# A change to a kernel

A Trainium2 kernel in Tile. Each change is traced through the code before it is run; then its result is given, and at the end why.

## The inputs

From the reference program:

~~~python
D_MODEL = 1024
BATCH = 1
SEQ = 512
DEPTH = 1
CTX_LEN = 256
GRID_W = 64
EPS = 1e-6
HG_HEADS = 4
HG_DK = 128
HG_DV = 128
HG_KDIM = HG_HEADS * HG_DK
HG_WIDTH = HG_HEADS * HG_DV
CHUNK = 32
HY_WIDTH = 512
HY_SHORT = 3
HY_EMB = 33
HY_FILTER_HIDDEN = 64
HY_FILTER_SCALE = 0.05
HY_DECAY_TARGET = 1e-2
HY_FAST_PCT = 0.3
HY_SLOW_PCT = 1.5
SPLIT_POINTS = (HG_KDIM, 2 * HG_KDIM, 3 * HG_KDIM, 3 * HG_KDIM + HG_WIDTH,
                3 * HG_KDIM + 2 * HG_WIDTH, 3 * HG_KDIM + 2 * HG_WIDTH + 3 * HY_WIDTH)
IN_WIDTH = 3 * HG_KDIM + 2 * HG_WIDTH + 3 * HY_WIDTH + 2 * D_MODEL
N_GROUPS = 4
EXPERTS_PER_GROUP = 8
TOP_K = 2
D_EXPERT = 512
kernel_name = "hybrid_hgrn2_hyena_hmoe_dit_block"
F32 = jnp.float32
~~~

The reference program's inputs, by name, type and shape:

~~~text
x: float32 [1, 512, 1024]
c: float32 [1, 1024]
ctx: float32 [1, 256, 1024]
c_ctx: float32 [1024]
ada_w: float32 [1, 1024, 6144]
ada_b: float32 [1, 6144]
norm1_g: float32 [1, 1024]
norm2_g: float32 [1, 1024]
w_in: float32 [1, 1024, 6144]
hgrn_lb: float32 [2, 2, 512]
hgrn_norm_g: float32 [1, 128]
hy_conv_w: float32 [1, 3, 1536]
hy_conv_b: float32 [1, 1536]
hy_filt_w1: float32 [1, 33, 64]
hy_filt_b1: float32 [1, 64]
hy_filt_freq1: float32 [1, 64]
hy_filt_w2: float32 [1, 64, 64]
hy_filt_b2: float32 [1, 64]
hy_filt_freq2: float32 [1, 64]
hy_filt_w3: float32 [1, 64, 1024]
hy_d: float32 [1, 512]
w_proj_a: float32 [1, 512, 1024]
w_proj_b: float32 [1, 512, 1024]
w_out: float32 [1, 1024, 1024]
moe_router_g_w: float32 [1, 1024, 4]
moe_router_g_b: float32 [1, 4]
moe_router_e_w: float32 [1, 4, 1024, 8]
moe_router_e_b: float32 [1, 4, 8]
moe_w_gate: float32 [1, 4, 8, 1024, 512]
moe_w_up: float32 [1, 4, 8, 1024, 512]
moe_w_down: float32 [1, 4, 8, 512, 1024]
final_norm_g: float32 [1024]
~~~

## The kernel

This version passes the check below. Parts that the changes do not touch are left out, as marked.

~~~python
import math
from contextlib import ExitStack
from itertools import chain, islice
import concourse.bass as bass
import concourse.tile as tile
from concourse import mybir
from concourse.bass import ds
from concourse._compat import with_exitstack
F32 = mybir.dt.float32
F32R = mybir.dt.float32r
BF = mybir.dt.bfloat16
I32 = mybir.dt.int32
AF = mybir.ActivationFunctionType
OP = mybir.AluOpType
AX = mybir.AxisListType
P = 128
T = 512
NT = 4
TC = 256
D = 1024
KD = 8
EPS = 1e-6
NE = 32
CAP = 64
NEXTRA = 20
NA = 19
NB = 23
NJ = 14
NU = 3
N8 = 10
FIX = 4
# ... lines 32 to 34 left out
ORD = (7, 0, 3, 2, 4, 5, 1, 6)
LEAD = 4
EV = (2, 3, 1, 2, 2, 2, 2, 3)
R3 = 4
R4 = 2
LAG = 4
AHEAD = 2
ADA = 2
NV = 5
NW = 12
PART = (slice(0, 512), slice(512, 768), slice(768, 1024))
PN = (0, 2)
UK = 7
YP = 0
VB_ = (8, 6, 7, 9, 5)
NL = 2
UNITS = ((0, 2, 64), (2, 2, 64), (16, 4, 32), (4, 1, 128), (6, 2, 64), (8, 2, 64), (10, 2, 64), (20, 4, 32),
         (5, 1, 128), (12, 2, 64), (24, 4, 32), (14, 2, 64), (28, 4, 32))
PLAN = (26, 28, 36, 38, 44, 54, 57, 62, 76, 80, 84, 94, 112)
TWO_PI_HI = 6.28125
TWO_PI_LO = 2.0 * math.pi - 6.28125
MAGIC = 12582912.0
C_ID, C_MF, C_MD, C_ONE, C_TRI, C_TOK, C_WT, C_I32, C_HALF, C_WG, C_N = 0, 128, 256, 288, 416, 544, 548, 580, 612, 614, 618
C_TIE, C_ADJ, C_E = 0, 32, 64
@with_exitstack
def kernel_body(ctx: ExitStack, tc: tile.TileContext, a, out, dbg=None):
    nc = tc.nc
    V, G = nc.vector, nc.gpsimd
    dbg = dbg or {}
    PSUM = bass.MemoryType.PSUM
    NOSYNC = mybir.DependencyInfo(mybir.DependencyClass.NoSync, mybir.DependencyReason.DATA)
    def dump(name, tile_ap, idx=None):
        if name in dbg:
            dst = dbg[name] if idx is None else dbg[name][idx]
            nc.sync.dma_start(dst, tile_ap)
    const = ctx.enter_context(tc.tile_pool(name="const", bufs=1))
    dram = ctx.enter_context(tc.tile_pool(name="dram", bufs=1, space=bass.MemoryType.DRAM))
    pp = ctx.enter_context(tc.tile_pool(name="pp", bufs=1, space=PSUM))
    base = ctx.enter_context(tc.tile_pool(name="base", bufs=1))
    mid = ctx.enter_context(tc.tile_pool(name="mid", bufs=1))
    front = ExitStack()
    fp = front.enter_context(tc.tile_pool(name="front", bufs=1))
    def ps_mm(shape=(P, 512)):
        return pp.tile(list(shape), F32, name="ps_mm", tag="mm", bufs=4)
    def ps_t(shape=(P, 512)):
        return pp.tile(list(shape), F32, name="ps_t", tag="t", bufs=4)
    def th(name, shape=(P, 512), dt=F32):
        return fp.tile(list(shape), dt, name=name, tag="h", bufs=NB)
    def tj(name, shape=(P, 512), dt=F32):
        return fp.tile(list(shape), dt, name=name, tag="j", bufs=NJ)
    def ts(name, shape=(P, 512), dt=F32):
        return fp.tile(list(shape), dt, name=name, tag="s", bufs=3)
    def ta(name, shape=(P, 2, 512), dt=F32):
        return mid.tile(list(shape), dt, name=name, tag="a", bufs=NA)
    def unit(name, shape, dt=F32):
        return base.tile(list(shape), dt, name=name, tag="w8", bufs=NU)
    gate, users = [None], []
    def act(o, i, f, **kw):
        r = nc.scalar.activation(o, i, f, **kw)
        if f not in (AF.Copy, AF.Identity, AF.Square):
            users.append(r)
            if gate[0] is not None:
                tc.add_manual_dep(r.ins, gate[0].ins.name, NOSYNC, reason="activation table")
        return r
    def act_set(name):
        p = nc.scalar.preload_act_table_set(name)
        for r in users:
            tc.add_manual_dep(p.ins, r.ins.name, NOSYNC, reason="activation table")
        users.clear()
        gate[0] = p
    EXPLN, SIGM, SILU = "natural_log_exp_and_others", "sigmoid_and_others", "silu_and_others"
    def mm(o, l, r, start=True, stop=True):
        nc.tensor.matmul(o, l, r, start=start, stop=stop)
    def mm3(o, l, r, start, stop):
        mm(o, l[1], r[0], start, False)
        mm(o, l[0], r[1], False, False)
        mm(o, l[0], r[0], False, stop)
    def split(view, shape):
        hi = fp.tile(list(shape), F32R, name="wh", tag="wh", bufs=2)
        lo = fp.tile(list(shape), F32R, name="wl", tag="wl", bufs=2)
        act(hi, view, AF.Copy)
        V.tensor_sub(lo, view, hi)
        return hi, lo
    def later(r):
        return tc.keep_in_program_order(r)
    cst = const.tile([P, C_N], F32, name="cst")
# ... lines 121 to 125 left out
    cT = const.tile([P, 2, KD], F32, name="cT")
    pfr = th("pfr", (4, 64))
    for j, n in enumerate(("hy_filt_b1", "hy_filt_freq1", "hy_filt_b2", "hy_filt_freq2")):
        nc.scalar.dma_start(pfr[j:j + 1], a[n])
    nc.scalar.dma_start(cT[:, 0, :], a["c"][0].rearrange("(p k) -> p k", k=KD))
# ... lines 131 to 136 left out
    eps_t = const.tile([P, 1], F32, name="eps_t")
# ... lines 138 to 156 left out
    zero = const.tile([P, 512], BF, name="zero")
    V.memset(zero, 0.0)
    def warm(n):
        p = ps_t()
        for i in range(n):
            mm(p, zero[:, 0:P], zero)
    pf = const.tile([P, 4], F32, name="pf")
    prm = const.tile([P, P], F32, name="prm", tag="prm")
    def cw(w, n):
        return prm[:, w * 12 + n:w * 12 + n + 1]
    def cb(n):
        return prm[:, 36 + n:37 + n]
    def hyd(n):
        return prm[:, 48 + n:49 + n]
    ng = prm[:, 68:69]
    xs_d = dram.tile([T, D], F32, name="xs_d")
    mrow_d = dram.tile([4, D], F32, name="mrow_d")
    ada_v = a["ada_w"][0].rearrange("(p k) n -> p k n", k=KD)
    w_in_v = a["w_in"][0].rearrange("(k p) n -> p k n", p=P)
    def columns2(c0, c1):
        w = unit("wi", (P, 2, KD, P))
        nc.sync.dma_start(w[:, 0], w_in_v[:, :, c0:c0 + P])
        nc.sync.dma_start(w[:, 1], w_in_v[:, :, c1:c1 + P])
        return w[:, 0], w[:, 1]
    def columns(c0):
        w = unit("wi", (P, KD, 256))
        nc.sync.dma_start(w, w_in_v[:, :, c0:c0 + 256])
        return w[:, :, 0:P], w[:, :, P:2 * P]
# ... lines 185 to 212 left out
    def ada_row(k):
        for j in range(4):
            mm(pada[32 * j:32 * j + 32], ccs[:, k, :], aws[k][j], k == 0, k == KD - 1)
# ... lines 216 to 225 left out
    ccs = const.tile([P, KD, 32], F32, name="ccs")
# ... lines 227 to 230 left out
    def sin_layer(ps, b, f, nm):
        x = tj(nm + "a", (P, 256))
        V.tensor_scalar(x, ps, pf[:, b:b + 1], pf[:, f:f + 1], op0=OP.add, op1=OP.mult)
        n = tj(nm + "n", (P, 256))
        V.tensor_scalar(n, x, 1.0 / (2.0 * math.pi), MAGIC, op0=OP.mult, op1=OP.add)
        V.tensor_scalar(n, n, MAGIC, None, op0=OP.subtract)
        V.scalar_tensor_tensor(x, n, -TWO_PI_HI, x, op0=OP.mult, op1=OP.add)
        V.scalar_tensor_tensor(x, n, -TWO_PI_LO, x, op0=OP.mult, op1=OP.add)
        V.tensor_scalar(x, x, 3.1415925, -3.1415925, op0=OP.min, op1=OP.max)
        s = tj(nm + "s", (P, 256))
        act(s, x, AF.Sin)
        return s
# ... lines 243 to 250 left out
    def rstd_of(x, nm, junk, n=D):
        ss = const.tile([P, 1], F32, name=nm + "s", tag="st", bufs=8)
        act(junk, x, AF.Square, accum_out=ss)
        act(ss, ss, AF.Ln, scale=1.0 / n, bias=eps_t)
        r = const.tile([P, 1], F32, name=nm + "r", tag="st", bufs=8)
        act(r, ss, AF.Exp, scale=-0.5)
        return r
    hp, hm, xn = [None] * 4, [None] * 4, []
    def filters(m):
        ph = []
        for j in range(2):
            for h in range(2):
                r = slice(64 * h, 64 * h + 64)
                ph.append(ps_t())
                mm(ph[-1], h2f[r, m * P:(m + 1) * P], w3[j][r])
        for h in range(2):
            for j, (dst, nm) in enumerate(((hp, "hp"), (hm, "hm"))):
                dst[m + 2 * h] = tj(f"{nm}{m + 2 * h}")
                V.tensor_mul(dst[m + 2 * h], ph[2 * j + h], dec[m + 2 * h])
    def placed(i):
        x, p = xts[i], ps_t()
        mm(p, rowp[:, 1, i * P:(i + 1) * P], rowp[:, 0])
        V.tensor_add(x[:, 0:512], x[:, 0:512], p)
        G.tensor_add(x[:, 512:1024], x[:, 512:1024], cpos)
    def normed(i):
        r = rstd_of(xts[i], "x", th("junk", (P, D), BF))
        xn.append(ta("xn", (P, D)))
        V.tensor_scalar(xn[i], xts[i], r, None, op0=OP.mult)
# ... lines 279 to 304 left out
    def dft(b, srcs, new, tabs):
        r = []
        for _ in dft_steps(b, srcs, srcs, new, r, tabs=tabs):
            pass
        return r
    def new_a():
        t = ta("spec")
        return t[:, 0], t[:, 1]
# ... lines 313 to 342 left out
    VLO = (0, 2, 4, 6)
    def turned(k, pool):
        p = pool()
        for i in range(NT):
            nc.tensor.transpose(p[:, i * P:(i + 1) * P], xn[i][:, k * P:(k + 1) * P], ident)
        return p
    for i, x in enumerate(xts):
        nc.sync.dma_start(xs_d[i * P:(i + 1) * P, :], x)
    pre = [turned(k, ps_mm) for k in range(3)]
# ... lines 352 to 359 left out
    gc = const.tile([P, 2, KD], F32, name="gc", tag="gc")
    sc = const.tile([P, 2, KD], F32, name="sc")
    def by_k(x):
        return x.rearrange("p (j k) -> p k j", k=4)
    def shift_scale(j):
        V.tensor_add(by_k(sc[:, j]), pc[:, :, 0, :, j], by_k(prm[:, 81:89]))
        V.tensor_add(by_k(gc[:, j]), pc[:, :, 1, :, j], by_k(prm[:, 89:97]))
        V.scalar_tensor_tensor(gc[:, j], gc[:, j], 1.0, prm[:, 73:81], op0=OP.add, op1=OP.mult)
# ... lines 368 to 371 left out
    ws = [[fp.tile([P, KD, P], F32R, name=n, tag=n, bufs=2) for n in ("wh", "wl")] for w in firsts]
    pair = [ps_mm() for w in ws]
    def high(j):
        act(ws[j][0], firsts[j], AF.Copy)
    def low(j, eng):
        eng.tensor_sub(ws[j][1], firsts[j], ws[j][0])
    def partial(j, k):
        hi, lo = ws[j]
        mm3(pair[j], (hi[:, k], lo[:, k]), (hT[k][:, 0], hT[k][:, 1]), k == 0, k == KD - 1)
    raw = []
    def ready(k):
        if k + 5 < KD:
            pre.append(turned(k + 5, (ps_t, ps_mm, ps_t)[k]))
        raw.append(ts("hraw"))
        g, s = gc[:, 0, k:k + 1], sc[:, 0, k:k + 1]
        V.tensor_scalar(raw[k], pre[k], g, s, op0=OP.mult, op1=OP.add)
        hT.append(ta("hT", dt=F32R))
        act(hT[k][:, 0], pre[k], AF.Identity, scale=g, bias=s)
    def rest(k):
        (V if k in VLO else G).tensor_sub(hT[k][:, 1], raw[k], hT[k][:, 0])
# ... lines 392 to 395 left out
    for k in range(KD):
        if k + 1 < KD:
            ready(k + 1)
        else:
            for _ in ks[1]:
                pass
        rest(k)
        if k == 1:
# ... lines 404 to 409 left out
    def parts_of(w):
        return split(w, (P, KD, P))
    def times_x(w, more=None, at=0):
        p = ps_mm()
        for k in range(KD):
            if k == at and more is not None:
                more()
            mm3(p, (w[0][:, k], w[1][:, k]), (hT[k][:, 0], hT[k][:, 1]), k == 0, k == KD - 1)
        return p
    def times_ctx(w):
        q = ps_mm((P, TC))
        for k in range(KD):
            mm3(q, (w[0][:, k], w[1][:, k]), (hcT[k // 2][:, k % 2, 0], hcT[k // 2][:, k % 2, 1]), k == 0, k == KD - 1)
        return q
    def proj(w):
        return times_x(parts_of(w))
    def conv3(u, p, n):
        act(u, p, AF.Identity, scale=cw(1, n), bias=cb(n))
        V.scalar_tensor_tensor(u[:, 1:T], p[:, 0:T - 1], cw(0, n), u[:, 1:T], op0=OP.mult, op1=OP.add)
        V.scalar_tensor_tensor(u[:, 0:T - 1], p[:, 1:T], cw(2, n), u[:, 0:T - 1], op0=OP.mult, op1=OP.add)
    hcT = []
    def norm_ctx():
# ... lines 432 to 439 left out
        for kk in range(KD // 2):
            p = ps_t((P, 2, TC))
            h = th("hraw", (P, 2, TC))
            for k2 in range(2):
                k = 2 * kk + k2
                for i, x in enumerate(cts):
                    nc.tensor.transpose(p[:, k2, i * P:(i + 1) * P], x[:, k * P:(k + 1) * P], ident)
            for k2 in range(2):
# ... lines 448 to 454 left out
    def weights():
        for j in range(1, 4):
            yield from columns2(2560 + P * j, 3072 + P * j)
        for j in range(0, 4, 2):
            yield from columns(3584 + P * j)
        for h in range(4):
            yield from columns2(512 + P * h, 1024 + P * h)
            yield from columns2(1536 + P * h, P * h)
        for c in range(2):
            yield from columns(2048 + 256 * c)
# ... lines 465 to 469 left out
    def evac(n, p):
        if n < 8:
            j = n // 2
            if n % 2 == 0:
                conv3(u[j], p, j)
            else:
                x1 = tj("x1")
                conv3(x1, p, 4 + j)
                G.tensor_mul(u[j], u[j], x1)
        else:
            conv3(x0[n - 8], p, n)
    def in_parts(x, new, eng, shape=(P, 512)):
        hi, lo = new("hi", shape, F32R), new("lo", shape, F32R)
        act(hi, x, AF.Copy)
        eng.tensor_sub(lo, x, hi)
        return hi, lo
# ... lines 486 to 490 left out
    def advance(n):
        nonlocal last
        p = times_x(seq.pop(0))
        seq.append(parts_of(next(wsrc)))
        evac(n - 1, last)
        last = p
# ... lines 497 to 504 left out
    def turned_u():
        for m in range(4):
            par, aa = divmod(m, 2)
            p = ps_t()
            for j in range(4):
                nc.tensor.transpose(p[:, j * P:(j + 1) * P], u[j][:, 256 * aa + par:256 * aa + 256:2], ident)
            x, lo = th("uth", dt=F32R), tj("utl", dt=F32R)
            act(x, p, AF.Copy)
            V.tensor_sub(lo, p, x)
            ut.append((x, lo))
    last = times_x(seq.pop(0), turned_u, UK)
    seq.append(parts_of(next(wsrc)))
    Y = []
    def product(b, r):
        re0, re1, s0, s1 = r
        kr0, kr1, ks0, ks1 = kf[b]
        pr = []
        for re, s, kr, ks in ((re0, s0, kr0, ks0), (re1, s1, kr1, ks1)):
            t = tj("yt")
# ... lines 524 to 529 left out
            V.tensor_add(re, re, s)
            pr.append((yr, re))
            yield
        (yr0, ys0), (yr1, ys1) = pr
        A, B, C, Dd = (th(f"Y{n}{b}") for n in range(4))
        V.tensor_add(A, yr0, yr1)
# ... lines 536 to 538 left out
        yield
        Y.append([in_parts(x, (th, tj)[b], (G, G, V, V)[n] if YP else V) for n, x in enumerate((A, B, C, Dd))])
        yield
    def new_j():
        return tj("dx"), tj("dy")
    def project():
        p = times_x(seq.pop(0))
        seq.append(parts_of(next(wsrc)))
        return p
# ... lines 548 to 570 left out
    Z, ZC, VB, VC, Q, S = {}, {}, {}, {}, {}, {}
    def gate_of(h, d, w):
        p, q = times_x(w), times_ctx(w)
        if d == 0:
            ZC[h] = tj("zc", (P, 2, TC))
        Z[d, h] = tj("z")
        act(Z[d, h], p, AF.Copy)
        V.tensor_copy(ZC[h][:, d], q)
# ... lines 579 to 605 left out
    lbc = const.tile([P, 3, 8], F32, name="lbc")
    mx = const.tile([P, 8], F32, name="lbm")
    V.tensor_max(mx, prm[:, 52:60], prm[:, 60:68])
    e01 = const.tile([P, 2, 8], F32, name="lbe")
# ... lines 610 to 616 left out
    def lb(d, h):
        return lbc[:, 0, d * 4 + h:d * 4 + h + 1]
    def oml(d, h):
        return lbc[:, 1, d * 4 + h:d * 4 + h + 1]
    smask = fp.tile([P, T + 32], F32, name="smask")
# ... lines 622 to 624 left out
    def steps_x(w, p):
        for k in range(KD):
            mm3(p, (w[0][:, k], w[1][:, k]), (hT[k][:, 0], hT[k][:, 1]), k == 0, k == KD - 1)
            yield 2
    def steps_ctx(w, q):
        for k in range(KD):
            mm3(q, (w[0][:, k], w[1][:, k]), (hcT[k // 2][:, k % 2, 0], hcT[k // 2][:, k % 2, 1]), k == 0, k == KD - 1)
            yield 1
    def following():
        seq.extend(parts_of(w) for w in [next(wsrc, None)] if w is not None)
# ... lines 635 to 662 left out
    def gate_steps(h, d):
        w, p, q = seq.pop(0), ps_mm(), ps_mm((P, TC))
        yield from steps_x(w, p)
        Z[d, h] = tj("z")
        act(Z[d, h], p, AF.Copy)
        yield from steps_ctx(w, q)
        following()
        if d == 0:
            ZC[h] = tj("zc", (P, 2, TC))
        V.tensor_copy(ZC[h][:, d], q)
    gr = []
    def readout_gates():
        for n in range(4):
            w, p = seq.pop(0), ps_mm()
            yield from steps_x(w, p)
            following()
            x = tj("g")
            act(x, p, AF.Copy)
            gr.append(x)
# ... lines 682 to 696 left out
    at = fp.tile([P, 4, P], F32, name="at", tag="at")
    atd = fp.tile([P, 4, 32], F32, name="atd")
# ... lines 699 to 727 left out
    def r4(x):
        return x.rearrange("p (b l c) -> p b l c", l=4, c=32)
    def r16(x):
        return x.rearrange("p (j c) -> p j c", c=32)
    def gla(d, h, lf):
# ... lines 733 to 745 left out
        E = const.tile([P, 4, 4], F32, name="E", tag="E", bufs=2)
# ... lines 747 to 757 left out
        F = const.tile([P, 4, 16], F32, name="F", tag="F", bufs=2)
# ... lines 759 to 778 left out
        KU = th("KU")
# ... lines 780 to 790 left out
        pk = ps_t((P, 3, P))
        for n, b in enumerate(bs):
            nc.tensor.transpose(pk[:, n], KU[:, b * P:(b + 1) * P], ident)
        kut = th("kut")[:, 0:384].rearrange("p (b c) -> p b c", c=P)
        act(kut, pk, AF.Copy)
        yield
        pu = ps_t((P, 3, P))
        for n, b in enumerate(bs):
            mm(pu[:, n], kut[:, n], VB[h][:, b])
        s = S[d, h]
        for n, b in enumerate(bs):
            nb = b + 1 if d == 0 else b - 1
            V.scalar_tensor_tensor(s[:, nb], s[:, b], F[:, b, 8:9], pu[:, n], op0=OP.mult, op1=OP.add)
# ... lines 804 to 827 left out
        for i in range(4):
            pr = slice(32 * i, 32 * i + 32)
            if d == 0:
                V.tensor_mul(at[pr, :, 32 * i:], ps[pr, :, 32 * i:],
                             maskf[pr, 32 * i:][:, None, :].to_broadcast([32, 4, P - 32 * i]))
            else:
                if i > 0:
                    V.tensor_copy(at[pr, :, 0:32 * i], ps[pr, :, 0:32 * i])
                x = at[pr, :, 32 * i:32 * i + 32]
                V.tensor_add(x, x, atd[pr])
    def core(h, sgc, sg):
        cs = [ctx_state(d, h, sgc[:, d]) for d in range(2)]
# ... lines 840 to 843 left out
        for _ in range(2):
# ... lines 845 to 871 left out
    def readout(h):
        ot, sq = late.pop(0)
        act(sq, sq, AF.Ln, bias=eps_t)
        act(sq, sq, AF.Exp, scale=-0.5)
        V.tensor_mul(ot, ot, sq)
        O[h] = ot
    O, late = {}, []
    def fill(h):
        yield from value_query(h)
        if h < 3:
            for d in range(2):
                yield from gate_steps(h + 1, d)
        else:
            yield from readout_gates()
    PLACES = PLAN
    at_, pos = [], 0
    for h in range(4):
        r = sig_head(h)
        c = core(h, *r)
        for n, x in enumerate(PLACES):
            at_.append((pos + x, h, c))
        next(c)
        for n, cost in enumerate(fill(h)):
            pos += cost
            if (h, n) == (0, KD):
# ... lines 897 to 903 left out
        _, hh, c = at_.pop(0)
# ... lines 905 to 909 left out
    def branch_cols(j, c0):
        w = unit("wp", (P, 4, 512))
        nc.sync.dma_start(w, wp_v[j][:, :, c0:c0 + 512])
        return [w[:, :, i * P:(i + 1) * P] for i in range(4)]
    def times_y(w, y):
        p = ps_mm()
        for k in range(4):
            mm3(p, (w[0][:, k], w[1][:, k]), y[k], k == 0, k == 3)
        return p
    ada = dict(n=0, loads=[], full=[])
    def ada_load():
        n = ada["n"]
        ada["n"] += 1
        if n < 2 * KD:
            c0 = 2048 + 2048 * (n // KD)
            ws = [th("ada") for j in range(4)]
            for j in range(4):
                nc.sync.dma_start(ws[j], ada_v[:, n % KD, c0 + j * 512:c0 + (j + 1) * 512])
            ada["loads"].append((n, ws))
# ... lines 929 to 955 left out
    def halves(hi, lo, w):
        act(hi, w, AF.Copy)
        V.tensor_sub(lo, w, hi)
        return hi, lo
    def gates():
        wg, wb = {}, {}
        def gate_cols(j, n):
            if j < 2:
                wg[j, n] = columns((5120, 4096)[j] + n * P)
# ... lines 965 to 986 left out
    def advance(f, y=None):
        p = f(seq.pop(0)) if y is None else f(seq.pop(0), y)
        seq.extend(w for w in [next(gsrc, None)] if w is not None)
        return p
# ... lines 991 to 1012 left out
    def out_raw(kk, hf):
        w = unit("wo", (P, 4, 512))
        nc.sync.dma_start(w, w_out_v[:, 4 * kk:4 * kk + 4, hf * 512:(hf + 1) * 512])
        return w
    def row(m, tile_):
        return nc.gpsimd.dma_start(tile_, mrow_d[m:m + 1, :].to_broadcast([P, D]))
# ... lines 1019 to 1022 left out
    c0 = const.tile([P, 36], F32, name="c0")
    nc.sync.dma_start(c0[:, 0:4], a["moe_router_g_b"].to_broadcast([P, 4]))
    nc.sync.dma_start(c0[:, 4:36], a["moe_router_e_b"].rearrange("o g e -> o (g e)").to_broadcast([P, 32]))
    L = const.tile([P, NT, 36], F32, name="L")
    ss = const.tile([P, 2, NT], F32, name="ss")
    mk = const.tile([P, 3, KD], F32, name="mk")
    mp = const.tile([P, 3, KD], F32, name="mp")
# ... lines 1030 to 1056 left out
    def mixed(n):
        hl = ta("mix", dt=F32R)
        act(hl[:, 0], es[n], AF.Copy)
        V.tensor_sub(hl[:, 1], es[n], hl[:, 0])
        mix.append((hl[:, 0], hl[:, 1]))
    def parts_wo0():
        for k in range(4):
            wo0.append(halves(th("woh", dt=F32R), th("wol", dt=F32R), wr0[:, k]))
# ... lines 1065 to 1109 left out
    def steps(g, n=KD):
        for i in range(n):
            next(g)
# ... lines 1113 to 1135 left out
    def next_wo1():
        k = len(wo1)
        if k < 6:
            hl = tj("woh", dt=F32R), tj("wol", dt=F32R)
        else:
            hl = fp.tile([P, 2, 512], F32R, name="wo", tag=("wh", "wl")[k - 6], bufs=2)
            hl = hl[:, 0], hl[:, 1]
        w = raw1[k // 4][:, k % 4]
        G.tensor_mul(w, w, gt1[1])
        wo1.append(halves(*hl, w))
    def beside(o, r):
        steps(o, 4)
        next(r)
        steps(o, 2)
        next(r)
        steps(o, 2)
# ... lines 1152 to 1161 left out
    def fetch_a(u, e, half):
        w = [ta("ew", (P, 2, 512)) for i in range(2)]
        for i in range(2):
            nc.sync.dma_start(w[i], wsrc[u][e][:, 4 * half + 2 * i:4 * half + 2 * i + 2])
        return [w[i // 2][:, i % 2] for i in range(4)]
    AA = const.tile([P, 2, NT, NE], BF, name="AA", tag="prm")
    A, A1 = AA[:, 0], AA[:, 1]
    gm = const.tile([P, NT], F32, name="gm", tag="gc")
    m8 = const.tile([P, NT, 8], F32, name="m8", tag="F", bufs=2)
    rs = fp.tile([P, 512], F32, name="rs", tag="at")
# ... lines 1172 to 1218 left out
    def slots(i):
        t = rs[:, 384 + 4 * i:388 + 4 * i]
        V.scalar_tensor_tensor(t, pq[:, i, 0:4], 1.0, A[:, i, 0:4], op0=OP.add, op1=OP.mult)
        yield
        V.tensor_tensor(oh0[i // 2][:, i % 2], io[:, None, :].to_broadcast([P, 4, CAP]),
                        t[:, :, None].to_broadcast([P, 4, CAP]), op=OP.is_equal)
        yield
    hh2 = []
    def finish(i):
        yield from router(i, 1)
        r = const.tile([P, 1], F32, name="r2", tag="st", bufs=8)
# ... lines 1230 to 1261 left out
    def run(n):
        for i in range(n):
            k = rest.pop(0)
            if isinstance(k, int):
                steps(g[k], 1)
            else:
                pre(*k)
# ... lines 1269 to 1273 left out
    for _ in ro[0]:
# ... lines 1275 to 1282 left out
    def pre(i, ks=range(0, KD, 2)):
        for k in ks:
            for j in range(2):
                for part in (1, 0):
                    mm(pg[k // 2][:, j], hh2[i][part][:, k + j], oh0[i // 2][:, i % 2], i == 0 and part == 1 and j == 0,
                       i == NT - 1 and part == 0 and j == 1)
# ... lines 1289 to 1318 left out
    r32 = const.tile([P, 2, NT, NE], F32, name="r32", tag="zero")
# ... lines 1320 to 1324 left out
    stream = ctx.enter_context(tc.tile_pool(name="stream", bufs=1, reuse_waits="tile"))
    streamb = ctx.enter_context(tc.tile_pool(name="streamb", bufs=1, reuse_waits="tile"))
    post = ctx.enter_context(tc.tile_pool(name="post", bufs=1, reuse_waits="tile"))
    def pt_(name, shape, tag=None, bufs=1, dt=F32):
        return post.tile(list(shape), dt, name=name, tag=tag or name, bufs=bufs)
    def unit2(name, shape, n):
        if n < NV:
            return stream.tile(list(shape), F32, name=name, tag="va", bufs=NV)
        if n in firstb:
            return firstb.pop(n)
        return streamb.tile(list(shape), F32, name=name, tag=f"vb{n}", bufs=1)
    firstb = {}
    for n in VB_:
        firstb[n] = streamb.tile([P, 4, 512], F32, name="ew", tag=f"vb{n}", bufs=1)
# ... lines 1339 to 1345 left out
    def rt(name, shape, dt=F32):
        return pt_(name, [P] + list(shape), dt=dt)
    def one_hot(pl, us):
        oh = pt_("oh", (P, NT, 4, P), "oh", 1, F32R)
        for m, (s0, n, cap) in enumerate(us):
            V.tensor_tensor(oh[:, :, m, 0:n * cap].rearrange("p i (a b) -> p i a b", b=cap),
                            iota[:, None, None, 0:cap].to_broadcast([P, NT, n, cap]),
                            pl[:, :, s0:s0 + n][:, :, :, None].to_broadcast([P, NT, n, cap]), op=OP.is_equal)
        return oh
# ... lines 1355 to 1365 left out
    W = rt("W", (2, NT))
# ... lines 1367 to 1380 left out
    LAST = len(UNITS) - 1
    swap = {}
    def expert(s):
        if s < FIX:
            return s
        if s not in swap:
            swap[s] = nc.values_load(ids[0:1, s:s + 1], engines=[mybir.EngineType.SP], min_val=0, max_val=NE - 1)
        return swap[s]
    def fetch(u, e, half):
        k = 4 if u < 2 else 2
        n = ring[0] % (NU + N8)
        ring[0] += 1
        w = unit("ew", (P, 4, 512)) if n < NU else unit2("ew", (P, 4, 512), n - NU)
        w = w.rearrange("p a b -> p (a b)").rearrange("p (k f) -> p k f", k=k)
        ks = slice(k * half, k * half + k)
        if isinstance(e, int):
            nc.sync.dma_start(w, wsrc[u][e][:, ks])
        else:
            nc.sync.dma_start(w, wsrc[u][ds(e, 1)].rearrange("o p k f -> (o p) k f")[:, ks])
        return [w[:, i] for i in range(k)]
    def load(u, j):
        s0, n, _ = UNITS[j]
        r = [[] for q in range(n)]
        for half in range(2):
            for q in range(n):
                r[q] += early[q] if u == 1 and half == 1 and j == 0 else fetch(u, expert(s0 + q), half)
        return r
    def slot_info(oh, sel, cap, auxs):
        p = ps_t((P, 2))
        for q, x in enumerate(auxs):
            for i in range(NT):
                mm(p[cap * q:cap * q + cap], oh[(slice(None), i) + sel(q)].bitcast(F32), x[:, i, :], i == 0, i == NT - 1)
        si = pt_("si", (P, 4), "si", 8)
        V.tensor_copy(si[:, 0:2], p)
        return si
    def spread(si, half=None):
        o = pt_("ohw", (P, T), "ohw", 1, F32R)
        if half is None:
            V.tensor_scalar(o, iota, si[:, 0:1], None, op0=OP.is_equal)
        else:
            V.tensor_scalar(o, iota, si[:, 0:1], half, op0=OP.is_equal, op1=OP.mult)
        return o
    def evac_g(dve, o, p, k):
        g, s = (mp[:, m, k:k + 1] for m in (1, 0))
        if dve:
            V.tensor_scalar(o, p, g, s, op0=OP.mult, op1=OP.add)
        else:
            act(o, p, AF.Identity, scale=g, bias=s)
    def gather(oh, n, ks=range(KD)):
        for k in ks:
            p = ps_t()[:, 0:n]
            for i in range(NT):
                for part in (1, 0):
                    mm(p, hh2[i][part][:, k], oh[:, i].rearrange("p a b -> p (a b)")[:, 0:n], i == 0 and part == 1,
                       i == NT - 1 and part == 0)
            yield k, p
    def infos(oh, us):
        r = []
        for m, (s0, n, cap) in enumerate(us):
            r.append(slot_info(oh, lambda q: (m, slice(cap * q, cap * q + cap)), cap,
                               [aux[:, :, s0 + q] for q in range(n)]))
        return r
    def prepare(j, n, out):
# ... lines 1444 to 1449 left out
        for k, p in gather(oh, n * P):
            evac_g(k % 2, xg[k // 2][:, k % 2, 0:n * P], p, k)
            yield
        si = infos(oh, us)
        for m in range(n):
            out[j + m].append(si[m])
    def hidden(j, xg, first=None, ps=None):
        gu = []
        _, n, cap = UNITS[j]
        for _ in islice(first or (), AHEAD):
            pass
        for u in range(2):
            w = load(u, j)
# ... lines 1463 to 1476 left out
    def turn(hd):
        p = ps_t((P, 4, P))
        for k in range(4):
            nc.tensor.transpose(p[:, k], hd[:, k::4], ident)
        hT = pt_("hT", (P, 4, P), "hid", 1)
        act(hT, p, AF.Copy)
        return hT
    def parts(yh, yl, p, si, g):
        V.scalar_tensor_tensor(p, p, si[:, 1:2], g, op0=OP.mult, op1=OP.mult)
        act(yh, p, AF.Copy)
        V.tensor_sub(yl, p, yh)
    def down(j, hT, si):
        w = load(2, j)
        _, n, cap = UNITS[j]
        py = [ps_mm() for hf in range(2)]
# ... lines 1492 to 1494 left out
                    c = slice(cap * q, cap * q + cap)
                    mm(py[hf][c], hT[:, k, c], w[q][k][:, hf * 512:(hf + 1) * 512], k == 0, k == 3)
        yh, yl = ta("yh", dt=F32R), ta("yl", dt=F32R)
        for hf in range(2):
            parts(yh[:, hf], yl[:, hf], py[hf], si, gt2[:, hf * 512:(hf + 1) * 512])
        return si, yh, yl
    def add(i, hf, ow, yh, yl):
        p = ps_t()
        mm(p, ow[:, i * P:(i + 1) * P], yl, True, False)
        mm(p, ow[:, i * P:(i + 1) * P], yh, False, True)
        xs = xacc[i][:, hf * 512:(hf + 1) * 512]
        V.tensor_add(xs, xs, p)
    def add_steps(si, yh, yl):
        ow = spread(si)
        for i in range(NT):
            for hf in range(2):
                add(i, hf, ow, yh[:, hf], yl[:, hf])
                yield
    def add_back(si, yh, yl):
        for _ in add_steps(si, yh, yl):
            pass
    def one_gather(pl, au):
        oh = pt_("oh", (P, NT, 4, P), "oh", 1, F32R)
        V.tensor_tensor(oh[:, :, 0, 0:CAP], iota[:, None, 0:CAP].to_broadcast([P, NT, CAP]),
                        pl.to_broadcast([P, NT, CAP]), op=OP.is_equal)
        t = ta("xe")
        xe, he = t[:, 0].rearrange("p (k c) -> p k c", k=KD), t[:, 1]
        for k, p in gather(oh, CAP):
            evac_g(k % 2, xe[:, k], p, k)
        return xe, he, slot_info(oh, lambda q: (0, slice(0, CAP)), CAP, [au, au])
    def one_mm(xe, w):
        p = ps_mm((P, P, 2))
        for k in range(KD):
            for hh in range(2):
                mm(p[64 * hh:64 * hh + 64], xe[:, k],
                   w[k].rearrange("p (c k) -> p c k", k=4)[:, :, 2 * hh:2 * hh + 2], k == 0, k == KD - 1)
        return p
    def one_hidden(ge, t):
        hd, hT = t[:, 0:256].rearrange("p (c k) -> p c k", k=2), t[:, 256:512].rearrange("p (k a b) -> p k a b", k=2, a=2)
        act(hd, ge[0], AF.Silu)
        V.tensor_mul(hd, hd, ge[1])
        p = ps_t((P, 2, 2, CAP))
        for k in range(2):
            nc.tensor.transpose(p[:, k], hd[:, :, k], ident)
        act(hT, p, AF.Copy)
        return hT
    def one_down(hT, w, si):
        py = ps_mm()
        for k in range(4):
            for hf in range(2):
                mm(py[64 * hf:64 * hf + 64], hT[:, k % 2, k // 2], w[k][:, hf * 512:(hf + 1) * 512], k == 0, k == 3)
        t = ta("yh", dt=F32R)
        yh, yl = t[:, 0], t[:, 1]
        for hf in range(2):
            r = slice(64 * hf, 64 * hf + 64)
            parts(yh[r], yl[r], py[r], si[r], gt2[r, hf * 512:(hf + 1) * 512])
        return yh, yl
    def one_add(si, yh, yl):
        for hf in range(2):
            ow = spread(si, cst[:, C_HALF + hf:C_HALF + hf + 1])
            for i in range(NT):
                add(i, hf, ow, yh, yl)
    def extra(n):
        q, t = r32[:, 0], r32[:, 1]
        V.tensor_scalar(q[:, 0], xo[:, 1], n, None, op0=OP.is_le)
        V.scalar_tensor_tensor(q[:, 0], xo[:, 2], n, q[:, 0], op0=OP.is_gt, op1=OP.mult)
        s = pt_("s", (P, 4), "xs", 1)
        V.scalar_tensor_tensor(q[:, 1], q[:, 0], 1.0, idf[:, 0], op0=OP.mult, op1=OP.mult, accum_out=s[:, 0:1])
        V.tensor_scalar(q[:, 1], xo[:, 1], n, -1.0, op0=OP.subtract, op1=OP.add)
        V.scalar_tensor_tensor(q[:, 2], q[:, 1], float(CAP), q[:, 0], op0=OP.mult, op1=OP.mult, accum_out=s[:, 1:2])
        ei = pt_("ei", (P, 1), "ei", 1, I32)
        V.tensor_copy(ei, s[:, 0:1])
        e = nc.values_load(ei[0:1, 0:1], engines=[mybir.EngineType.SP], min_val=0, max_val=NE - 1)
        au = pt_("au", (P, NT, 2), "xau", 1)
        pl = pt_("pl", (P, NT, 1), "xpl", 1)
        qb = q[:, 0][:, None, :].to_broadcast([P, NT, NE])
        V.tensor_copy(au[:, :, 0], aux[:, :, 0, 0])
        V.tensor_tensor(t, aux[:, :, :, 1], qb, op=OP.mult)
        V.tensor_reduce(au[:, :, 1], t, axis=AX.X, op=OP.add)
        V.tensor_tensor(t, place, qb, op=OP.mult)
        V.tensor_reduce(pl[:, :, 0], t, axis=AX.X, op=OP.add)
        V.tensor_scalar(pl, pl, s[:, 1:2], None, op0=OP.add)
        xe, he, si = one_gather(pl, au)
        def matrix(u):
            r = []
            for half in range(2):
                k = 4 if u < 2 else 2
                w = wx[u % 2][half].rearrange("p a b -> p (a b)").rearrange("p (k f) -> p k f", k=k)
                nc.sync.dma_start(w, wsrc[u][ds(e, 1)].rearrange("o p k f -> (o p) k f")[:, k * half:k * half + k])
                r += [w[:, i] for i in range(k)]
            return r
        ge = [one_mm(xe, matrix(u)) for u in range(2)]
        one_add(si, *one_down(one_hidden(ge, he), matrix(2), si))
    xgs = [ta("xg", (P, KD, P)) for m in range(2)]
    for m in range(2):
        for k in range(KD):
            evac_g(k // 2 % 2, xgs[m][:, k].rearrange("p (a b) -> p a b", b=CAP), pg[k // 2][:, k % 2, 2 * m:2 * m + 2], k)
    order.enter_context(tc.manual_schedule(engines={mybir.EngineType.PE}))
    firstx = [lambda k, x=x: x[:, k] for x in xgs]
    hd = hidden(0, firstx[0], ps=ps_t)
    ready = [list(r) for r in zip(firstx, infos(one_hot(pw[:, :, 0], UNITS[0:2]), UNITS[0:2]))]
    place = rt("place", (NT, NE))
    nd = NE
    key, kc, cc, rank = rt("key", (NE,)), rt("kc", (1,)), rt("cc", (1,)), rt("rank", (1,))
    junk = rt("junk", (NE,))
    one_r = rt("one_r", (NE,))
    V.memset(one_r, 1.0)
    V.scalar_tensor_tensor(key, cnt, float(NE), slt[:, C_TIE:C_TIE + NE], op0=OP.mult, op1=OP.add)
    V.scalar_tensor_tensor(junk[0:nd], key[0:nd], 1.0, ident[0:nd, 0:NE], op0=OP.mult, op1=OP.mult, accum_out=kc[0:nd])
    V.scalar_tensor_tensor(junk[0:nd], cnt[0:nd], 1.0, ident[0:nd, 0:NE], op0=OP.mult, op1=OP.mult, accum_out=cc[0:nd])
    V.scalar_tensor_tensor(junk[0:nd], key[0:nd], kc[0:nd], one_r[0:nd], op0=OP.is_gt, op1=OP.mult, accum_out=rank[0:nd])
    perm = rt("perm", (3, NE))
    V.tensor_scalar(perm[0:nd, 0], i32[0:nd], rank[0:nd], None, op0=OP.is_equal)
    V.tensor_scalar(perm[0:nd, 1], perm[0:nd, 0], slt[0:nd, C_E:C_E + 1], None, op0=OP.mult)
    V.tensor_scalar(perm[0:nd, 2], perm[0:nd, 0], cc[0:nd], None, op0=OP.mult)
    idf, ids = rt("idf", (2, NE)), rt("ids", (NE,), I32)
    def ranked():
        p = ps_t((P, 2, NE))
        mm(p, ones_m[0:nd], perm[0:nd, 1:3])
        V.tensor_scalar(idf, p, float(P), None, op0=OP.mult)
        V.tensor_copy(ids, idf[:, 0])
        yield
        pwt = pt_("pwt", (P, 2, NT, P), "oh", 1)
        for m in range(2):
            p = ps_t((P, NT, P))
            for i in range(NT):
                nc.tensor.transpose(p[0:nd, i], pw[:, i, m], ident)
            V.tensor_copy(pwt[0:nd, m], p[0:nd])
            yield
        p = ps_t((P, 2, NT, NE))
        for m in range(2):
            for i in range(NT):
                mm(p[:, m, i], pwt[0:nd, m, i], perm[0:nd, 0])
        V.tensor_copy(place, p[:, 0])
        V.tensor_copy(aux[:, :, FIX:NE, 1], p[:, 1, :, FIX:NE])
        yield
    xo = rt("xo", (3, NE))
    one_n = rt("one_n", (NE,), BF)
    nxi = rt("nxi", (1,), I32)
    def past():
        adj = slt[:, C_ADJ:C_ADJ + NE]
        n = idf[:, 1]
        V.tensor_sub(n, n, adj)
        V.tensor_tensor(place, place, adj[:, None, :].to_broadcast([P, NT, NE]), op=OP.subtract)
        V.tensor_scalar(xo[:, 0], n, float(CAP), None, op0=OP.is_gt)
        for m in range(2, T // CAP + 1):
            V.scalar_tensor_tensor(xo[:, 0], n, float(m * CAP), xo[:, 0], op0=OP.is_gt, op1=OP.add)
        V.memset(one_n, 1.0)
        V.tensor_tensor_scan(xo[:, 2], one_n, xo[:, 0], 0.0, op0=OP.mult, op1=OP.add)
        V.tensor_sub(xo[:, 1], xo[:, 2], xo[:, 0])
        V.tensor_copy(nxi, xo[:, 2, NE - 1:NE])
    def last_units():
        n = ring[0] % (NU + N8)
        ring[0] += 1
        return unit("ew", (P, 4, 512)) if n < NU else unit2("ew", (P, 4, 512), n - NU)
    def fetch_last(c):
        src = [wsrc[2][ds(expert(S0 + q), 1)].rearrange("o p k f -> (o p) k f") for q in range(NS)]
        for h in range(2):
            for q in range(NS):
                nc.sync.dma_start(wd[h][q][:, :, c], src[q][:, 2 * h:2 * h + 2, c])
    def final_gain():
        fgr, fs = ta("fgr", (P, D)), ta("fs", (P, D))
        nc.gpsimd.dma_start(fgr[0:1], a["final_norm_g"][None, :])
        V.tensor_scalar(fgr[0:1], fgr[0:1], float(P), None, op0=OP.mult)
        for hf in range(2):
            p = ps_t()
            mm(p, ones_m[0:1], fgr[0:1, hf * 512:(hf + 1) * 512])
            act(fs[:, hf * 512:(hf + 1) * 512], p, AF.Copy)
        return fs
    y = None
    S0, NS, CS = UNITS[LAST]
    for j in range(LAST):
        first = None
        if j % 4 == 1:
            first = prepare(j + 1, min(4, LAST - j), ready)
            if j > 1:
                next(first)
        more = [ranked()] if j == 0 else []
        if y is not None:
            more.append(add_steps(*y))
        more = chain(*more)
        for _ in islice(more, 3):
            pass
        hT = turn(hd)
        for _ in more:
            pass
        if j == 1:
            next(first)
        if j == LAST - 1:
            fs = final_gain()
        y = down(j, hT, ready[j][1])
        if j + 4 > LAST and first is not None:
            past()
        hd = hidden(j + 1, ready[j + 1][0], first)
    si = ready[LAST][1]
    wd = [[last_units().rearrange("p a b -> p (a b)").rearrange("p (k f) -> p k f", k=2) for q in range(NS)]
          for h in range(2)]
    for c in (slice(0, PART[2].start), PART[2]):
        fetch_last(c)
    wx = [[last_units() for half in range(2)] for u in range(2)]
    add_back(*y)
    order.close()
    nx = rt("nx", (1,))
    V.memset(nx, -1.0)
    rv = nc.values_load(nxi[0:1, 0:1], min_val=0, max_val=NEXTRA)
    with tc.If(rv > 0, label="past"):
        with tc.For_i(0, NEXTRA, 1):
            V.tensor_scalar(nx, nx, 1.0, None, op0=OP.add)
            extra(nx)
    order.enter_context(tc.manual_schedule(engines={mybir.EngineType.PE, mybir.EngineType.DVE}))
    ow = spread(si).bitcast(F32)
    act_set(EXPLN)
    hT = turn(hd)
    yf = ta("y", (P, D))
    sf = const.tile([P, 3, NT], F32, name="sf", tag="ss")
    o = [ta("o", (P, D)) for i in range(NT)]
    def last_down(n, ks):
        c = PART[n]
        for k in ks:
            for q in range(NS):
                t = slice(CS * q, CS * q + CS)
                mm(py[n][t, 0:c.stop - c.start], hT[:, k, t], wd[k // 2][q][:, k % 2, c], k == 0, k == 3)
    def scaled(n):
        c = PART[n]
        V.scalar_tensor_tensor(yf[:, c], py[n][:, 0:c.stop - c.start], si[:, 1:2], gt2[:, c], op0=OP.mult, op1=OP.mult)
    def last_add(n, i, p):
        c = PART[n]
        xs = xacc[i][:, c]
        V.tensor_add(xs, xs, p)
        act(o[i][:, c], xs, AF.Square, accum_out=sf[:, n, i:i + 1])
        if n == 0:
            G.tensor_mul(xs, xs, fs[:, c])
    def last_spread(n):
        c = PART[n]
        r = []
        for i in range(NT):
            p = ps_t()[:, 0:c.stop - c.start]
            if n == 0:
                mm(p, ow[:, i * P:(i + 1) * P].bitcast(F32R), yl, True, False)
                mm(p, ow[:, i * P:(i + 1) * P].bitcast(F32R), yh, False, True)
            else:
                mm(p, ow[:, i * P:(i + 1) * P], yf[:, c])
            r.append(p)
        return r
    def normed(i):
        r = const.tile([P, 1], F32, name="r3", tag="st", bufs=8)
        act(r, sf[:, 2, i:i + 1], AF.Ln, scale=1.0 / D, bias=sf[:, 0, i:i + 1])
        act(r, r, AF.Exp, scale=-0.5)
        c = PART[0]
        if i in PN:
            V.tensor_scalar(o[i][:, c], xacc[i][:, c], r, None, op0=OP.mult)
        else:
            act(o[i][:, c], xacc[i][:, c], AF.Copy, scale=r)
        c = slice(c.stop, D)
        V.scalar_tensor_tensor(o[i][:, c], xacc[i][:, c], r, fs[:, c], op0=OP.mult, op1=OP.mult)
        nc.sync.dma_start(out[0, i * P:(i + 1) * P], o[i])
    py = [ps_mm() for n in range(3)]
    for k in range(4):
        last_down(0, (k,))
        last_down(1, (k,))
    scaled(0)
    scaled(1)
    yh, yl = ta("yh", dt=F32R)[:, 0], ta("yl", dt=F32R)[:, 0]
    act(yh, yf[:, PART[0]], AF.Copy)
    V.tensor_sub(yl, yf[:, PART[0]], yh)
    for i, p in enumerate(last_spread(0)):
        last_add(0, i, p)
    last_down(2, range(2))
    for i, p in enumerate(last_spread(1)):
        last_add(1, i, p)
    V.tensor_add(sf[:, 0], sf[:, 0], sf[:, 1])
    V.tensor_scalar(sf[:, 0], sf[:, 0], 1.0 / D, EPS, op0=OP.mult, op1=OP.add)
    last_down(2, range(2, 4))
    scaled(2)
    for i, p in enumerate(last_spread(2)):
        last_add(2, i, p)
        if i >= NL:
            normed(i - NL)
    for i in range(NT - NL, NT):
        normed(i)
    order.close()
_INS = ['x', 'c', 'ctx', 'c_ctx', 'ada_w', 'ada_b', 'norm1_g', 'norm2_g', 'w_in', 'hgrn_lb', 'hgrn_norm_g',
        'hy_conv_w', 'hy_conv_b', 'hy_filt_w1', 'hy_filt_b1', 'hy_filt_freq1', 'hy_filt_w2', 'hy_filt_b2',
        'hy_filt_freq2', 'hy_filt_w3', 'hy_d', 'w_proj_a', 'w_proj_b', 'w_out', 'moe_router_g_w',
        'moe_router_g_b', 'moe_router_e_w', 'moe_router_e_b', 'moe_w_gate', 'moe_w_up', 'moe_w_down',
        'final_norm_g']
def constants():
    import numpy as np
    from ml_dtypes import bfloat16 as bf
    f = np.float32
    p = np.arange(P)
    cst = np.zeros((P, C_N), f)
    cst[:, C_ID:C_ID + P] = np.eye(P)
    cst[:, C_MF:C_MF + P] = p[:, None] <= p[None, :]
    cst[:, C_MD:C_MD + 32] = p[:, None] % 32 >= np.arange(32)[None, :]
    cst[:, C_ONE:C_ONE + P] = 1.0 / P
    cst[:, C_TRI:C_TRI + P] = p[:, None] < p[None, :]
    cst[:, C_TOK:C_TOK + 4] = np.arange(4)[None, :] * P + p[:, None] + 1
    cst[:, C_I32:C_I32 + 32] = np.arange(32)[None, :]
    cst[:, C_HALF] = p < 64
    cst[:, C_HALF + 1] = p >= 64
    cst[:, C_WT:C_WT + NE] = (NE - np.arange(NE)[None, :]) / 64.0
    cst[:, C_WG:C_WG + 4] = 1e30 * (4 - np.arange(4)[None, :])
    slt = np.zeros((P, 2 * NE + 1), f)
    slt[:, C_TIE:C_TIE + NE] = np.where(np.arange(NE) < FIX, 1e5 * (FIX - np.arange(NE)), NE - 1 - np.arange(NE))[None, :]
    for s0, n, cap in UNITS:
        slt[:, C_ADJ + s0:C_ADJ + s0 + n] = cap - CAP
    slt[:, C_E] = p
    q = D // 4
    om = (f(1.0) / np.power(f(10000.0), np.arange(q, dtype=f) / f(q), dtype=f)).astype(f)
    def emb(n):
        g = (np.arange(n, dtype=f)[:, None] * om[None, :]).astype(np.float64)
        return np.concatenate([np.sin(g), np.cos(g)], axis=1).astype(f)
    t = np.arange(T)
    e = emb(8)
    parts = []
    for _ in range(3):
        parts.append(e.astype(bf))
        e = e - parts[-1].astype(f)
    hot = (np.arange(8)[:, None] == t[None, :] // 64).astype(bf)
    row = np.stack([np.concatenate(parts), np.concatenate([hot] * 3)], axis=1)
    cpos = emb(64)[p % 64]
    order = np.concatenate([2 * np.arange(256), 2 * np.arange(256) + 1])
    tl = np.linspace(0.0, 1.0, T, dtype=f)
    bands = 16
    ang = ((f(2.0 * math.pi) * np.arange(T, dtype=f) / f(T))[:, None]
           * np.linspace(1e-4, bands - 1, bands, dtype=f)[None, :]).astype(np.float64)
    z = np.concatenate([tl[:, None], np.cos(ang), -np.sin(ang)], axis=1).astype(f)
    z = np.ascontiguousarray(z[order].T)
    dl = np.abs(np.linspace(math.log(1e-2) / 1.5, math.log(1e-2) / 0.3, 512, dtype=f))
    dec = np.exp((-tl[:, None] * dl[None, :]).astype(np.float64)).astype(f)[order].reshape(4, P, 512)
    fr = (2 * np.arange(256) + 1)[:, None]
    te = 2 * np.arange(256)[None, :]
    th = [((fr * (te + s)) % 2048) * (np.pi / 1024.0) for s in (0, 1)]
    mats = [np.cos(th[0]), np.cos(th[1]), np.sin(th[0]), np.sin(th[1])]
    tabf = np.stack([m.T.reshape(2, P, 256).transpose(1, 0, 2) for m in mats], axis=1).astype(f)
    tabi = np.stack([(m / 512.0).reshape(2, P, 256).transpose(1, 0, 2) for m in mats], axis=1).astype(f)
    return {k: np.ascontiguousarray(v) for k, v in
            dict(k_slt=slt, k_cst=cst, k_row=row, k_cpos=cpos, k_z=z, k_dec=dec, k_tabf=tabf, k_tabi=tabi).items()}
def build(nc, inputs, dbg_shapes=None):
    import numpy as _np
    arrays, aps = {}, {}
    for name in _INS:
        arrays[f"in_{name}_dram"] = _np.ascontiguousarray(inputs[name])
    for name, v in constants().items():
        arrays[f"in_{name}_dram"] = v
    for key, v in arrays.items():
        aps[key[3:-5]] = nc.dram_tensor(key, v.shape, mybir.dt.from_np(v.dtype), kind="ExternalInput").ap()
    out = nc.dram_tensor("out_0_dram", (1, T, D), F32, kind="ExternalOutput").ap()
    dbg = {k: nc.dram_tensor(f"dbg_{k}", s, F32, kind="ExternalOutput").ap() for k, s in (dbg_shapes or {}).items()}
    with tile.TileContext(nc) as tc:
        kernel_body(tc, aps, out, dbg)
    return arrays
def kernel(**inputs):
    import concourse.bacc as _bacc
    from concourse.bass_utils import run_bass_kernel_spmd as _run
    nc = _bacc.Bacc("TRN2", target_bir_lowering=False, num_devices=1)
    arrays = build(nc, inputs)
    r = _run(nc, [arrays], core_ids=[0])
    return r.results[0]["out_0_dram"]
~~~

## The check

Each version is built for the chip and then run in the instruction-level simulator with its race detector on. The run must end, and the outputs must be finite and agree with the reference within bounds. A version can fail by a data race, a semaphore race, a deadlock, NaN or inf, wrong values, a read of memory that it has not written, or a refusal by the build. The simulator fills memory that was never written with NaN and refuses most reads of bytes that still belong to an earlier tile. Tile gives a tile its slot at its first write; tiles of one tag take their slots in the order in which the code first writes them, while other ready work may be reordered; a deadlock over slots is found when the kernel is built.

## Change 1, to the kernel above

~~~diff
--- before.py
+++ after.py
@@ -1692,7 +1692,6 @@
     for c in (slice(0, PART[2].start), PART[2]):
         fetch_last(c)
     wx = [[last_units() for half in range(2)] for u in range(2)]
-    add_back(*y)
     order.close()
     nx = rt("nx", (1,))
     V.memset(nx, -1.0)
@@ -1705,6 +1704,7 @@
     ow = spread(si).bitcast(F32)
     act_set(EXPLN)
     hT = turn(hd)
+    more = add_steps(*y)
     yf = ta("y", (P, D))
     sf = const.tile([P, 3, NT], F32, name="sf", tag="ss")
     o = [ta("o", (P, D)) for i in range(NT)]
@@ -1750,22 +1750,24 @@
         nc.sync.dma_start(out[0, i * P:(i + 1) * P], o[i])
     py = [ps_mm() for n in range(3)]
     for k in range(4):
+        for _ in islice(more, 2):
+            pass
         last_down(0, (k,))
-        last_down(1, (k,))
     scaled(0)
-    scaled(1)
     yh, yl = ta("yh", dt=F32R)[:, 0], ta("yl", dt=F32R)[:, 0]
     act(yh, yf[:, PART[0]], AF.Copy)
     V.tensor_sub(yl, yf[:, PART[0]], yh)
-    for i, p in enumerate(last_spread(0)):
+    last_down(1, range(4))
+    scaled(1)
+    pr = last_spread(0)
+    last_down(2, range(4))
+    for i, p in enumerate(pr):
         last_add(0, i, p)
-    last_down(2, range(2))
+    scaled(2)
     for i, p in enumerate(last_spread(1)):
         last_add(1, i, p)
     V.tensor_add(sf[:, 0], sf[:, 0], sf[:, 1])
     V.tensor_scalar(sf[:, 0], sf[:, 0], 1.0 / D, EPS, op0=OP.mult, op1=OP.add)
-    last_down(2, range(2, 4))
-    scaled(2)
     for i, p in enumerate(last_spread(2)):
         last_add(2, i, p)
         if i >= NL:
~~~

### Trace

1. The diff, in order.
   - Hunk 1 removes `add_back(*y)` before the `order.close()` that follows `wx`. It used one "ohw" tile, "t" PSUM tiles, `xacc`, and `yh`/`yl` of tag "a".
   - Hunk 2 creates `more = add_steps(*y)` after `ow = spread(si).bitcast(F32)` and `hT = turn(hd)`.
   - Hunk 3 advances `more` twice per `k`. It moves `last_down(1)` and `scaled(1)` behind the yh/yl split, moves all of `last_down(2)` ahead of the first `last_add`, and puts `scaled(2)` ahead of `last_spread(1)`. The tags are "mm" (4), "t" (4), "ohw" (1) and "a" (19).

2. Does the generator complete all its additions? `add_steps` yields once per `(i, hf)`, 4 x 2 = 8 times. The loop takes 4 x 2 = 8. Trip k=0 does (0,0),(0,1); k=2 does (2,0),(2,1); k=3 does (3,0),(3,1). Each `add` runs before its yield, so the eighth advance performs the last one. No addition is lost.

3. Is `xacc` squared or scaled before an addition reaches it? Behind the past loop, `last_add(0, ...)` is the first to square it and to run `G.tensor_mul(xs, xs, fs[:, c])`. It is written after the k loop, so all eight additions come first. Inside the past loop, `extra` also only adds into `xacc`. Moving a sum behind it changes rounding alone.

4. PSUM "mm": `py` takes three of four banks, in separate tiles, so starts in the three groups do not share a bank. In "t", `turn` uses one tile, each `add` one that `V.tensor_add(xs, xs, p)` drains, and `last_spread(0)` four. `last_spread(1)` asks for its four after the `last_add(0, ...)` calls have read the first four. `last_down(2)` in between takes none of that tag. These fit.

5. Operand order: `last_spread(0)` reads `yh`/`yl`, written after `scaled(0)`. `last_spread(1)` reads `yf[:, PART[1]]`, written by `scaled(1)`. `last_spread(2)` reads what `scaled(2)` wrote after all four k of `last_down(2)`. Each write precedes its read.

6. The "ohw" tag. `spread` does `o = pt_("ohw", (P, T), "ohw", 1, F32R)`, a single slot. `ow = spread(si).bitcast(F32)` runs eagerly: it allocates tile A and writes it with a `V.tensor_scalar`. `more = add_steps(*y)` is a generator, so its `ow = spread(si)` does not run at that line. It runs at the first advance, in trip k=0 of the new loop. That allocates tile B of the same tag, whose first write follows A's.

7. When is A free? Its readers are the matmuls in `last_spread`: `ow[:, i * P:(i + 1) * P]` at n = 0, 1 and 2, 4 x 2 + 4 + 4 = 16 matmuls. All are written after the k loop. The local `ow` in `add_steps` is another variable, so the outer name still points at A. A's slot is released only after the last matmul of `last_spread(2)`.

8. Could other ready work pass the blocked write? `order.enter_context(tc.manual_schedule(engines={mybir.EngineType.PE, mybir.EngineType.DVE}))` stands ahead of this section, so PE and DVE keep the written order. On DVE, B's `tensor_scalar` comes before `scaled(0)`, `scaled(1)` and `scaled(2)`. On PE, `mm(p, ow[:, i * P:(i + 1) * P], yl, True, False)` of the first `add` reads B and comes before `last_down(0, (0,))` and every `last_spread`.

9. Following the edges: B's write waits for A's release; the release waits for `last_spread(2)` on PE; those matmuls follow the `add` matmuls, which wait for B's write. A second loop closes on DVE alone: `last_spread(2)` needs `yf` from `scaled(2)`, queued behind B's write. Even free PE ordering would leave this one, since `scaled(0)`, needed by `last_spread(0)`, is behind it too.

10. Did the earlier order have this cycle? `add_back(*y)` made and consumed its tile before `ow` existed, and each `spread` in `one_add` is consumed by its own four `add` calls. Only the move makes two "ohw" tiles live together.

11. Remaining place: `yh`/`yl` of `y` now stay live through `extra`, which takes "a" tiles `xe` and `yh`. The total live count depends on partly left-out lines (`hidden`, `prepare`, `down`), so it stays open; the `si` tag has 8 slots. The NaN fill is not touched.

12. Forecast: the single "ohw" slot is needed by `add_steps` while `ow` holds it for matmuls ordered later. This is a cycle on every schedule, found when slots are allotted at build, ahead of any numeric effect. A deadlock is expected.

Verdict before the run: it deadlocks (chance of passing: 3 in 100).

### Result

The version deadlocked.

~~~text
DeadlockException: Deadlock detected!
Tile ohw_7937 (needed by I-7938, InstTensorScalarPtr from kernel.py::1419) is waiting for a slot of tag 'ohw' (without tag= or offset=, a tile's tag is its name) of pool 'post' (bufs=1); all of that tag's slots are held by ohw_7918.
If the tiles on a line above must be live at the same time, raise bufs= for their tag or give some of them another tag.
  line 1854, in kernel: arrays = build(nc, inputs)
  line 1847, in build: with tile.TileContext(nc) as tc:
~~~

## Trying a fix

Steps 6 to 9 found it: `ohw_7918` is tile A, the outer `ow`; `ohw_7937` is tile B, whose first write is `I-7938`, and "ohw" has bufs=1. Writing the outer `ow` after the k loop ends B's use first, needing no second slot.

~~~diff
--- before.py
+++ after.py
@@ -1702,5 +1702,4 @@
             extra(nx)
     order.enter_context(tc.manual_schedule(engines={mybir.EngineType.PE, mybir.EngineType.DVE}))
-    ow = spread(si).bitcast(F32)
     act_set(EXPLN)
     hT = turn(hd)
@@ -1758,4 +1757,5 @@
     act(yh, yf[:, PART[0]], AF.Copy)
     V.tensor_sub(yl, yf[:, PART[0]], yh)
+    ow = spread(si).bitcast(F32)
     last_down(1, range(4))
     scaled(1)
~~~

B is written at the first advance and read only by the eight additions, all ahead of the moved `ow` on PE and DVE; `last_spread(0)` comes after it, so no edge points back. No space is added. The remaining risk is tag "a": `yh` and `yl` of `y` stay live through `extra`, and left-out lines hide the total of 19 slots. A count of the printed tiles likely leaves room, so passing is expected. Chance of passing: 88 in 100.

The patched version passed the check.

The run confirms that the deadlock is gone and that no other fault shows in this check; the patched version was not run on a chip. The patch cures the fault and keeps the interleaved additions. It gives up writing the outer `ow` ahead of the loop. A second "ohw" slot, at 512 x 4 bytes more per partition, is another place to mend, untested. The forecast's "likely leaves room" for tag "a" was a guess at left-out lines; the pass bears it out without giving the count.

## Why change 1 failed

A tile of a one-slot tag can be written only after the last use of the tile before it, so that use must not wait, by engine order or by data, for the waiting write or its users. The rule comes from the message and from `pt_("ohw", (P, T), "ohw", 1, F32R)`. Before the change, `add_back(*y)` ran to its end before the outer `ow` was written, and that order protected the slot.

On a chip. The build stops while the instructions are being ordered, so no program exists and nothing reaches a chip.

The trace in hindsight. The forecast of a deadlock was right. Steps 6 to 9 decided it, and they hold. Recounted: 4 x 2 = 8 advances for eight yields, and 8 + 4 + 4 = 16 reading matmuls.

Step 11 left open the "a" slots, with `yh`/`yl` of `y` live through `extra`, because `hidden`, `prepare` and `down` are partly left out. The patched version keeps that longer life and the reordered `last_down` calls, and it passed, which settles those doubts for this check.

To carry over. When a call is replaced by a generator advanced later, find where its body takes its tile, and check whether tiles already written by then hold every slot of its tag, and whether the remaining uses that would free a slot wait, by engine order or by data, for the body's write or its users.
